# A change to a kernel

A Trainium2 kernel in Tile for eight cores. Each change is traced through the code before it is run; then its result is given, and at the end why.

## The inputs

From the reference program:

~~~python
D_MODEL = 1024
BATCH = 1
SEQ = 512
DEPTH = 2
GRID_W = 64
CTX_LEN = 256
HEAD_DIM = 64
FOURIER_GROUPS = 4
FOURIER_GROUP_DIM = 64
FOURIER_WIDTH = FOURIER_GROUPS * FOURIER_GROUP_DIM
RET_HEADS = 4
RET_DK = 64
RET_DV = 64
RET_QK_WIDTH = RET_HEADS * RET_DK
RET_WIDTH = RET_HEADS * RET_DV
RET_CHUNK = 128
ATT_HEADS = 8
ATT_KV_HEADS = 2
ATT_GROUP = ATT_HEADS // ATT_KV_HEADS
ATT_WIDTH = ATT_HEADS * HEAD_DIM
ATT_KV_WIDTH = ATT_KV_HEADS * HEAD_DIM
WINDOW = 128
ATT_BLOCK = 128
KEY_SPAN = ATT_BLOCK + 2 * WINDOW
D_MIX = FOURIER_WIDTH + RET_WIDTH + ATT_WIDTH
D_FF = 2816
N_MOD = 9
ROPE_BASE = 10000.0
ROPE_AXIS_PAIRS = HEAD_DIM // 4
NORM_EPS = 1e-6
NEG_INF = -1e30
IN_SIZES = (FOURIER_WIDTH, RET_QK_WIDTH, RET_QK_WIDTH, RET_WIDTH, RET_WIDTH, ATT_WIDTH, ATT_KV_WIDTH, ATT_KV_WIDTH)
IN_OFFSETS = tuple(int(o) for o in np.cumsum(IN_SIZES)[:-1])
D_IN = int(sum(IN_SIZES))
kernel_name = 'hybrid_fourier_retention_swa_macaron_dit'
def setup_float32(seed: int = 0) -> dict:
    key = jax.random.key(0)
    ks = jax.random.split(key, 16)
    nrm = jax.random.normal
    f32 = jnp.float32
    x = nrm(ks[0], (BATCH, SEQ, D_MODEL), f32)
    c = nrm(ks[1], (BATCH, D_MODEL), f32)
    ctx = nrm(ks[2], (BATCH, CTX_LEN, D_MODEL), f32)
    c_ctx = nrm(ks[3], (D_MODEL,), f32)
    norm_w = 1.0 + 0.05 * nrm(ks[4], (DEPTH, 3, D_MODEL), f32)
    w_ada = nrm(ks[5], (DEPTH, D_MODEL, N_MOD * D_MODEL), f32) * (0.5 * D_MODEL ** -0.5)
    b_ada = 0.02 * nrm(ks[6], (DEPTH, N_MOD * D_MODEL), f32)
    ffn_w_in = nrm(ks[7], (DEPTH, 2, D_MODEL, 2 * D_FF), f32) * (D_MODEL ** -0.5)
    ffn_w_out = nrm(ks[8], (DEPTH, 2, D_FF, D_MODEL), f32) * (D_FF ** -0.5)
    w_in = nrm(ks[9], (DEPTH, D_MODEL, D_IN), f32) * (D_MODEL ** -0.5)
    w_o = nrm(ks[10], (DEPTH, D_MIX, D_MODEL), f32) * (D_MIX ** -0.5)
    base_logit = jnp.asarray(np.log(2.0 ** (5.0 + np.arange(RET_HEADS)) - 1.0).astype(np.float32))
    ret_decay = base_logit[None, None, :] + 0.1 * nrm(ks[11], (DEPTH, 2, RET_HEADS), f32)
    ret_gn_w = 1.0 + 0.05 * nrm(ks[12], (DEPTH, RET_WIDTH), f32)
    attn_sink = 0.5 * nrm(ks[13], (DEPTH, ATT_HEADS), f32)
    final_norm_w = 1.0 + 0.05 * nrm(ks[14], (D_MODEL,), f32)
    return {'x': x, 'c': c, 'ctx': ctx, 'c_ctx': c_ctx, 'norm_w': norm_w, 'w_ada': w_ada, 'b_ada': b_ada,
            'ffn_w_in': ffn_w_in, 'ffn_w_out': ffn_w_out, 'w_in': w_in, 'w_o': w_o, 'ret_decay': ret_decay,
            'ret_gn_w': ret_gn_w, 'attn_sink': attn_sink, 'final_norm_w': final_norm_w}
def setup_float32(seed=0):
    import zlib
    import numpy as np
    out = dict(_drawn_inputs(seed))
    spreads = {}
    factors = {'ret_gn_w': 8.0, 'attn_sink': 44.893}
    for name, (base, spread) in spreads.items():
        noise = np.random.default_rng([zlib.crc32(name.encode()), seed]).standard_normal(out[name].shape)
        drawn = base * np.exp(spread * noise) if base else spread * noise
        out[name] = jnp.asarray(drawn.astype(out[name].dtype))
    for name, factor in factors.items():
        out[name] = (out[name] * factor).astype(out[name].dtype)
    return out
def setup_inputs():
    return {k: jnp.asarray(v).astype(jnp.bfloat16) for k, v in setup_float32(0).items()}
~~~

## The kernel

This version passes the check below. Parts that the changes do not touch are left out, as marked.

~~~python
import contextlib
import numpy as np
import ml_dtypes
from concourse import mybir, bass
from concourse.kernels.custom_comms.mesh import (
    tile_mesh_allgather_device,
    tile_mesh_einops_device,
)
BF = mybir.dt.bfloat16
F32 = mybir.dt.float32
I32 = mybir.dt.int32
ALU = mybir.AluOpType
ACT = mybir.ActivationFunctionType
AX = mybir.AxisListType
GROUP = [list(range(8))]
D_FF = 2816
FS = D_FF // 8
FT = [(0, 128), (128, 128), (256, 96)]
EPS = 1e-6
NEG = -1e30
RS_C = (0.37494554, -1.2510608, 1.8761166)
def input_shard_spec():
    return {}
def _tables():
# ... lines 25 to 41 left out
    t["cos"] = np.tile(np.cos(ang), (2, 1)).astype(b)
    t["sin"] = np.tile(np.sin(ang), (2, 1)).astype(b)
# ... lines 44 to 55 left out
    t["chan"] = np.tile(cs.reshape(128, 64), (4, 1)).astype(b)
# ... lines 57 to 65 left out
def kernel(tc, ins, outs):
    nc = tc.nc
    pid = nc.sync.partition_id()
    tabs = {k: nc.inline_tensor(v, name="tb_" + k) for k, v in _tables().items()}
    T = 32
    N = 256
    with contextlib.ExitStack() as es:
        P = lambda name, bufs=1, **kw: es.enter_context(tc.tile_pool(name=name, bufs=bufs, **kw))
        cst = P("cst")
        wp = P("wp")
        hp = P("hp")
        xp = P("xp")
        wk = P("wk", 1)
# ... lines 79 to 81 left out
        E = mybir.EngineType
        es.enter_context(tc.manual_schedule(engines={E.PE, E.DVE, E.Activation, E.SP}))
        last = {}
        def psum(shape, dt=F32):
            return pp.tile(shape, dt, tag="ps", name="ps")
        def mm(out, lhsT, rhs, start, stop):
            last["pe"] = nc.tensor.matmul(out, lhsT=lhsT, rhs=rhs, start=start, stop=stop)
            return last["pe"]
        slow = []
        def bleed(n=1):
            while n > 0 and slow:
                n -= 1
                for g in list(slow):
                    if next(g, slow) is slow:
                        slow.remove(g)
        def settle():
            while slow:
                bleed()
        class Woven:
            def __getattr__(self, name):
                op = getattr(nc.vector, name)
                def call(*a, **k):
                    r = op(*a, **k)
                    bleed()
                    return r
                return call
        V = Woven()
        def sync_after(inst, on):
            tc.add_manual_dep(
                inst.ins,
                on.ins.name,
                mybir.DependencyInfo(mybir.DependencyClass.Sync, mybir.DependencyReason.DATA),
                reason="pace",
            )
        def load(t, src):
            return nc.sync.dma_start(out=t, in_=src)
        def load2(t, src):
            return nc.scalar.dma_start(out=t, in_=src)
        queue = []
        def later(cost, t, src):
            queue.append((cost, t, src))
        def mark(name):
            queue.append(name)
        def pop():
            item = queue.pop(0)
            if isinstance(item, str):
                return 0.0
            cost, t, src = item
            if callable(t):
                t, src = t()
            sync_after(load(t, src), last["pe"])
            return cost
        debt = [0.0]
        def tick(budget=0.6):
            debt[0] += budget
            while queue and debt[0] > 0:
                debt[0] -= pop()
        def need(name):
            while name in queue:
                pop()
        dec = cst.tile([128, 4], BF, name="dec")
        rows = cst.tile([56, 128], BF, name="rows")
        rows2 = cst.tile([15, 128], BF, name="rows2")
        rows1 = cst.tile([19, 128], BF, name="rows1")
        r128 = lambda ap: ap.rearrange("(a b) -> a b", b=128)
        load2(rows1[0:8, :], r128(ins["c"][0]))
        load2(rows1[8:16, :], r128(ins["c_ctx"]))
        ident = cst.tile([128, 128], BF, name="ident")
        load2(ident[:], tabs["ident"][:, :])
        load2(rows[0:48, :], ins["norm_w"].rearrange("l n (a b) -> (l n a) b", b=128))
        load2(rows[48:56, :], r128(ins["final_norm_w"]))
        ada_groups = [(0, 0, 3, None), (0, 3, 6, 0), (1, 0, 3, 6), (1, 3, 3, 9), (1, 6, 3, 12)]
        wada = {}
        def ada_parts(gi):
            l, i0, n, r0 = ada_groups[gi]
            src = ins["w_ada"][l].rearrange("(k p) f -> p k f", p=128)[:, :, bass.ds(pid * (n * 128) + i0 * 1024, n * 128)]
            step = 4 if gi == 0 else 6 // n
            out = []
            for k in range(0, 8, step):
                def part(k=k):
                    if k == 0:
                        wada[gi] = wp.tile([128, 8, n * 128], BF, tag=("wada3", "wada6", "wada3", "wada6", "wada3")[gi], name="wada")
                    return wada[gi][:, k : k + step, :], src[:, k : k + step, :]
                out.append((0.6, part, None))
            return out
        load(rows1[16:19, :], r128(ins["b_ada"][0, bass.ds(pid * 384, 384)]))
        for c, f, _ in ada_parts(0):
            load(*f())
        xin = cst.tile([96, 1024], BF, name="xin")
        load(xin[64:96, :], ins["ctx"][0, bass.ds(pid * 32, 32), :])
        load(xin[0:32, :], ins["x"][0, bass.ds(pid * 32, 32), :])
        load(xin[32:64, :], ins["x"][0, bass.ds(pid * 32 + 256, 32), :])
        w1 = {}
        w2 = {}
        def ffn_parts(l, i):
            src = ins["ffn_w_in"][l, i].rearrange("(k p) f -> p k f", p=128)
            out = []
            for gu in range(2):
                for k in range(0, 8, 2):
                    def half(gu=gu, k=k):
                        if gu == 0 and k == 0:
                            w1[l, i] = wp.tile([128, 8, 2, FS], BF, tag="w1", name="w1", bufs=2)
                        return w1[l, i][:, k : k + 2, gu, :], src[:, k : k + 2, bass.ds(pid * FS + gu * D_FF, FS)]
                    out.append((0.55, half, None))
            for f, (o, n) in enumerate(FT):
                def part(f=f, o=o, n=n):
                    if f == 0:
                        w2[l, i] = wp.tile([128, 3, 1024], BF, tag="w2", name="w2", bufs=2)
                    return w2[l, i][0:n, f, :], ins["ffn_w_out"][l, i, bass.ds(pid * FS + o, n), :]
                out.append((0.8, part, None))
            return out
        wm = {}
        wo = {}
        def mix_parts(l):
            src = ins["w_in"][l].rearrange("(k p) f -> p k f", p=128)
            hd = pid // 2
            kv = pid // 4
            out = []
            for o, n, off in (
                (0, 64, pid * 64 + 1280),
                (64, 64, hd * 64 + 256),
                (128, 64, kv * 64 + 1792),
                (192, 64, hd * 64 + 512),
                (256, 64, hd * 64),
                (320, 32, pid * 32 + 1024),
                (352, 64, kv * 64 + 1920),
                (416, 32, pid * 32 + 768),
                (448, 32, hd * 128 + 800 - pid * 32),
            ):
                def part(o=o, n=n, off=off):
                    if o == 0:
                        wm[l] = wp.tile([128, 8, 480], BF, tag="wm", name="wm")
                    return wm[l][:, :, o : o + n], src[:, :, bass.ds(off, n)]
                out.append((0.75 if n == 64 else 0.45, part, None))
            for o, n, off in ((0, 64, pid * 64 + 512), (64, 32, pid * 32), (96, 32, pid * 32 + 256)):
                def part(o=o, n=n, off=off):
                    if o == 0:
                        wo[l] = wp.tile([128, 1024], BF, tag="wo", name="wo")
                    return wo[l][o : o + n, :], ins["w_o"][l, bass.ds(off, n), :]
                out.append((0.4 if n == 64 else 0.2, part, None))
            return out
        w00 = ffn_parts(0, 0)
        for c_, f, _ in w00[:4]:
            load(*f())
        load(
            dec[:].rearrange("p (a b) -> p a b", b=1),
            ins["ret_decay"].rearrange("l d h -> (l d) h")[:, bass.ds(pid // 2, 1)].partition_broadcast(128),
        )
        load(rows2[0:6, :], r128(ins["b_ada"][0, bass.ds(pid * 768 + 3072, 768)]))
        load(rows2[6:9, :], r128(ins["b_ada"][1, bass.ds(pid * 384, 384)]))
        load(rows2[9:12, :], r128(ins["b_ada"][1, bass.ds(pid * 384 + 3072, 384)]))
        load(rows2[12:15, :], r128(ins["b_ada"][1, bass.ds(pid * 384 + 6144, 384)]))
        tbl = {}
        def table(cost, name, src=None, shape=None, dt=BF):
            src = tabs[name][:, :] if src is None else src
            t = cst.tile(shape or [128, 128], dt, name="t_" + name)
            tbl[name] = t
            later(cost, t[:], src)
            return t
        ones = cst.tile([128, 128], BF, name="ones")
        nc.vector.memset(ones[:], 1.0)
        inv_d = cst.tile([128, 128], BF, name="inv_d")
        nc.vector.memset(inv_d[:], 1.0 / 1024)
        eps_hi = cst.tile([1, 96], BF, name="eps_hi")
        eps_lo = cst.tile([1, 96], BF, name="eps_lo")
        hi = float(np.float32(EPS).astype(ml_dtypes.bfloat16))
        nc.vector.memset(eps_hi[:], hi)
        nc.vector.memset(eps_lo[:], EPS - hi)
        dist = cst.tile([128, 1152], F32, name="dist")
        nc.gpsimd.iota(
            dist[:], pattern=[[1, 1152]], base=-384, channel_multiplier=-1, allow_small_or_imprecise_dtypes=True
        )
        cols1 = cst.tile([128, 19], F32, name="cols1")
        cth = cst.tile([128, 16], F32, name="cth")
        cond = cst.tile([128, 16], BF, name="cond")
        pst = psum([128, 19], BF)
        nc.tensor.transpose(pst[:], rows1[:], ident[0:19, 0:19])
        nc.vector.tensor_copy(cols1[:], pst[:])
        nc.scalar.activation(out=cth[:], in_=cols1[:, 0:16], func=ACT.Tanh, scale=0.5)
        dfw = cst.tile([128, 896], F32, name="dfw")
        drv = cst.tile([128, 896], F32, name="drv")
        d0 = dist[:, 0:896]
        nc.vector.tensor_scalar(out=dfw[:], in0=d0, scalar1=0.0, scalar2=1e30, op0=ALU.is_lt, op1=ALU.mult)
        nc.vector.tensor_scalar(out=cth[:], in0=cth[:], scalar1=0.5, scalar2=0.5, op0=ALU.mult, op1=ALU.add)
        nc.vector.tensor_tensor(out=cond[:], in0=cth[:], in1=cols1[:, 0:16], op=ALU.mult)
        nc.vector.tensor_scalar(out=drv[:], in0=d0, scalar1=0.0, scalar2=1e30, op0=ALU.is_gt, op1=ALU.mult)
        nc.vector.tensor_tensor(out=dfw[:], in0=dfw[:], in1=d0, op=ALU.max)
        nc.vector.scalar_tensor_tensor(out=drv[:], in0=d0, scalar=-1.0, in1=drv[:], op0=ALU.mult, op1=ALU.max)
        condv = cond[:].rearrange("p (c k) -> p k c", c=2)
        lg = cst.tile([128, 4], F32, name="lg")
        lgt = cst.tile([128, 4], F32, name="lgt")
        lga = cst.tile([128, 4], F32, name="lga")
        lg768 = cst.tile([128, 4], F32, name="lg768")
        nlg = cst.tile([128, 4], F32, name="nlg")
        cols = cst.tile([128, 56], F32, name="cols")
        cols2 = cst.tile([128, 15], F32, name="cols2")
        def log_decay_a():
            nc.scalar.activation(out=lga[:], in_=dec[:], func=ACT.Abs)
            nc.scalar.activation(out=lga[:], in_=lga[:], func=ACT.Exp, scale=-1.0)
        def log_decay_b():
            nc.scalar.activation(out=lga[:], in_=lga[:], func=ACT.Ln, bias=1.0)
            nc.scalar.activation(out=lgt[:], in_=lga[:], func=ACT.Tanh)
            p = psum([128, 15], BF)
            nc.tensor.transpose(p[:], rows2[:], ident[0:15, 0:15])
            nc.vector.tensor_copy(cols2[:], p[:])
            nc.vector.tensor_scalar(out=lgt[:], in0=dec[:], scalar1=0.0, scalar2=None, op0=ALU.min)
            nc.vector.tensor_tensor(out=lg[:], in0=lgt[:], in1=lga[:], op=ALU.subtract)
            nc.vector.tensor_scalar(out=lg[:], in0=lg[:], scalar1=-1e-20, scalar2=None, op0=ALU.min)
            nc.vector.tensor_scalar(out=lg768[:], in0=lg[:], scalar1=768.0, scalar2=None, op0=ALU.mult)
            nc.vector.tensor_scalar(out=nlg[:], in0=lg[:], scalar1=-1.0, scalar2=None, op0=ALU.mult)
        mods = {}
        def ada(gi):
            l, i0, n, r0 = ada_groups[gi]
            pm_ = psum([128, n, 2])
            for j in range(n):
                for k in range(8):
                    mm(pm_[:, j, :], wada[gi][:, k, j * 128 : (j + 1) * 128], condv[:, k, :], k == 0, k == 7)
            own = cst.tile([128, n, 2], F32, name="modown%d" % gi)
            own_i = nc.vector.tensor_tensor(
                out=own[:], in0=pm_[:], in1=(cols1[:, 16:19] if r0 is None else cols2[:, r0 : r0 + n]).unsqueeze(2).to_broadcast([128, n, 2]), op=ALU.add
            )
            allm = cst.tile([128, 8, n * 2], F32, name="modall%d" % gi)
            tile_mesh_allgather_device(
                tc, allm[:], own[:].rearrange("p a b -> p (a b)"), "R p f -> S p R f", replica_groups=GROUP
            )
            mv = allm[:].rearrange("p r (a c) -> p (r a) c", c=2)
            return own_i, (l, i0, n, mv)
        def ada_finish(state):
            l, i0, n, mv = state
            for i in range(n):
                src = mv[:, i * 8 : (i + 1) * 8, :].rearrange("p k c -> p c k")
                t = cst.tile([128, 2, 8], F32, name="mod%d_%d" % (l, i0 + i))
                kind = (i0 + i) % 3
                nrm = (i0 + i) // 3
                if kind == 1:
                    wv = cols[:, (l * 3 + nrm) * 8 : (l * 3 + nrm) * 8 + 8].unsqueeze(1).to_broadcast([128, 2, 8])
                    nc.vector.scalar_tensor_tensor(out=t[:], in0=src, scalar=1.0, in1=wv, op0=ALU.add, op1=ALU.mult)
                elif kind == 2 and nrm != 1:
                    nc.vector.tensor_scalar(out=t[:], in0=src, scalar1=0.25, scalar2=None, op0=ALU.mult)
                else:
                    nc.vector.tensor_copy(t[:], src)
                mods[l, i0 + i] = t
        CH = []
        for n_, (name, ci) in enumerate((("a", 0), ("b", 0), ("c", 1))):
            c = Obj()
            c.name, c.ci, c.slot = name, ci, n_
            c.h = hp.tile([128, 8, T], F32, name="h_" + name)
            CH.append(c)
        A, B, C = CH
        def load_h():
            sq = wk.tile([128, 8, 96], BF, tag="sq_all", name="sq")
            pxs = []
            for m0 in (0, 4):
                px = psum([128, 4, 96], BF)
                for m in range(4):
                    nc.tensor.transpose(px[:, m, :], xin[:, (m0 + m) * 128 : (m0 + m + 1) * 128], ident[0:96, 0:96])
                nc.scalar.activation(out=sq[:, m0 : m0 + 4, :], in_=px[:], func=ACT.Square)
                pxs.append(px)
            def keep():
                for m0, px in zip((0, 4), pxs):
                    for c in (C, A, B):
                        V.tensor_copy(c.h[:, m0 : m0 + 4, :], px[:, :, c.slot * 32 : c.slot * 32 + 32])
            return sq, keep
        def rsqrt_steps(v, y, shape, tag):
            yc = wk.tile(shape, F32, tag="nc" + tag, name="nc")
            t = wk.tile(shape, F32, tag="nt" + tag, name="nt")
            nc.vector.tensor_scalar(
                out=t[:].bitcast(I32), in0=v.bitcast(I32), scalar1=1, scalar2=-1, op0=ALU.arith_shift_right, op1=ALU.bitwise_xor
            )
            yield
            nc.vector.tensor_scalar(
                out=y.bitcast(I32), in0=t[:].bitcast(I32), scalar1=0x5F3759E0, scalar2=None, op0=ALU.add
            )
            yield
            nc.vector.tensor_tensor(out=t[:], in0=v, in1=y, op=ALU.mult)
            nc.vector.tensor_scalar(out=yc[:], in0=y, scalar1=RS_C[0], scalar2=None, op0=ALU.mult)
            yield
            nc.vector.tensor_tensor(out=t[:], in0=t[:], in1=y, op=ALU.mult)
            yield
            nc.vector.scalar_tensor_tensor(
                out=t[:], in0=t[:], scalar=RS_C[1] / RS_C[0], in1=t[:], op0=ALU.add, op1=ALU.mult
            )
            yield
            nc.vector.scalar_tensor_tensor(
                out=y, in0=t[:], scalar=RS_C[2] / RS_C[0], in1=yc[:], op0=ALU.add, op1=ALU.mult
            )
            yield
        def new_y(shape, tag):
            return wk.tile(shape, F32, tag="ny" + tag, name="ny")
        def square(c):
            sq = wk.tile([128, 8, T], BF, tag="sq" + c.name, name="sq")
            nc.scalar.activation(out=sq[:], in_=c.h[:], func=ACT.Square)
            return sq
        def mean_square(ps, sq):
            for m in range(8):
                mm(ps, inv_d[:], sq[:, m, :], m == 0, False)
            mm(ps, ones[0:1, :], eps_hi[:, 0 : ps.shape[1]], False, False)
            mm(ps, ones[0:1, :], eps_lo[:, 0 : ps.shape[1]], False, True)
        def modulate(c, l, nrm, ha, y):
            if ha is None:
                ha = wk.tile([128, 8, T], F32, tag="ha" + c.name, name="ha")
                a = mods[l, 3 * nrm + 1][:, c.ci, :].unsqueeze(2).to_broadcast([128, 8, T])
                nc.vector.tensor_tensor(out=ha[:], in0=c.h[:], in1=a, op=ALU.mult)
            s = mods[l, 3 * nrm][:, c.ci, :].unsqueeze(2).to_broadcast([128, 8, T])
            nc.vector.tensor_tensor(
                out=ha[:], in0=ha[:], in1=y.unsqueeze(1).to_broadcast([128, 8, T]), op=ALU.mult
            )
            xh = xp.tile([128, 8, T], BF, tag="xh" + c.name, name="xh")
            i = nc.vector.tensor_tensor(out=xh[:], in0=ha[:], in1=s, op=ALU.add)
            X = xp.tile([128, 8, 8 * T], BF, tag="X" + c.name, name="X")
            tile_mesh_allgather_device(
                tc, X[:], xh[:].rearrange("p a b -> p (a b)"), "R p f -> S p R f", replica_groups=GROUP, stream="ag"
            )
            c.X = X[:].rearrange("p r (k t) -> p k r t", k=8)
            return i
        def scatter(c, part):
            c.red = []
            for n, p in enumerate(part):
                w = 8 * T // len(part)
                red = xp.tile([128, w], BF, tag="red%d%s" % (n, c.name), name="red")
                reduce_scatter(red, p, n)
                c.red.append(red)
        def reduce_scatter(red, p, n):
            tile_mesh_einops_device(
                tc,
                red[:],
                p[:].rearrange("p s m t -> p s (m t)"),
                reduce="R p S f -> S p f",
                op=ALU.add,
                replica_groups=GROUP,
                stream="rs%d" % n if n else None,
            )
        def update(c):
            k = 8 // len(c.red)
            for n, red in enumerate(c.red):
                hv = c.h[:, n * k : n * k + k, :]
                nc.vector.tensor_tensor(out=hv, in0=hv, in1=red[:].rearrange("p (m t) -> p m t", m=k), op=ALU.add)
        state = {}
        def link_steps(c, l, nrm):
# ... lines 421 to 424 left out
            ha = wk.tile([128, 8, T], F32, tag="ha" + c.name, name="ha")
# ... lines 426 to 434 left out
            yield
        def ph1(c, l, nrm):
            state[c.name] = g = link_steps(c, l, nrm)
            next(g)
            next(g)
        def ph2(c, l, nrm):
            for _ in state.pop(c.name):
                pass
        evac_n = [0]
        def evac(out, in_, scale=None, act=None):
            if act is None:
                evac_n[0] += 1
                act = evac_n[0] % 2
            if act:
                return nc.scalar.activation(out=out, in_=in_, func=ACT.Copy, scale=1.0 if scale is None else scale)
            if scale is None:
                return nc.vector.tensor_copy(out, in_)
            return nc.vector.tensor_scalar(out=out, in0=in_, scalar1=scale, scalar2=None, op0=ALU.mult)
        def evac_part(c, part, po, m, l, mod, dve=(1, 4, 6)):
            g = mods[l, mod][:, c.ci, m : m + 1]
            k = 8 // len(part)
            evac(part[m // k][:, :, m % k, :], po.rearrange("p (s t) -> p s t", s=8), g, act=m not in dve)
        def new_part(c, n=1):
            return [xp.tile([128, 8, 8 // n, T], BF, tag="part%s%d%d" % (c.name, n, x), name="part") for x in range(n)]
        def ffn(c, l, i, mod, pieces=1, dve=(), early=False):
            acts = []
            for f, (o, n) in enumerate(FT):
                pg = psum([128, N])
                pu = psum([128, N])
                th = wk.tile([128, N], F32, tag="th", bufs=2, name="th")
                for k in range(8):
                    mm(pg[0:n, :], w1[l, i][:, k, 0, o : o + n], c.X[:, k], k == 0, k == 7)
                if early and f == 0:
                    yield
                nc.scalar.activation(out=th[0:n, :], in_=pg[0:n, :], func=ACT.Tanh, scale=0.5)
                sg = wk.tile([128, N], F32, tag="sg", bufs=2, name="sg")
                V.scalar_tensor_tensor(
                    out=sg[0:n, :], in0=th[0:n, :], scalar=1.0, in1=pg[0:n, :], op0=ALU.add, op1=ALU.mult
                )
                for k in range(8):
                    mm(pu[0:n, :], w1[l, i][:, k, 1, o : o + n], c.X[:, k], k == 0, k == 7)
                a = wk.tile([128, N], BF, tag="act%d" % f, bufs=2, name="act")
                V.tensor_tensor(out=a[0:n, :], in0=sg[0:n, :], in1=pu[0:n, :], op=ALU.mult)
                acts.append(a)
                yield
            part = new_part(c, pieces)
            def down(po, m, fs):
                for f in fs:
                    n = FT[f][1]
                    mm(po, w2[l, i][0:n, f, m * 128 : (m + 1) * 128], acts[f][0:n, :], f == 0, f == 2)
            po = [psum([128, N]) for _ in range(3)]
            for m in range(3):
                down(po[m][:], m, (0, 1))
            for m in range(3):
                down(po[m][:], m, (2,))
                evac_part(c, part, po[m][:], m, l, mod, dve)
            yield
            for m in range(3, 8):
                po = psum([128, N])
                down(po[:], m, (0, 1, 2))
                evac_part(c, part, po[:], m, l, mod, dve)
                if m in (5, 7):
                    yield
            scatter(c, part)
        def holder(nt, name):
            o = Obj()
            o.name, o.nt, o.N = name, nt, nt * 128
            return o
        def open_mix(o, l, need_out):
            o.V = wk.tile([128, o.nt, 128], BF, tag="V" + o.name, name="V")
            o.K = wk.tile([128, o.N], BF, tag="K" + o.name, name="K")
            if need_out:
                o.Q = wk.tile([128, o.N], BF, tag="Q" + o.name, name="Q")
                o.f = wk.tile([64, o.N], BF, tag="f" + o.name, name="f")
                o.gate = wk.tile([32, o.N], F32, tag="gt" + o.name, name="gt")
                o.Y = wk.tile([128, o.N], BF, tag="Y" + o.name, name="Y")
        def tileproj(c, l, c0, n):
            p = psum([128, N])
            for k in range(8):
                mm(p[0:n, :], wm[l][:, k, c0 : c0 + n], c.X[:, k], k == 0, k == 7)
            return p
        def qk(c, o, off, l, nm):
# ... lines 517 to 523 left out
            raw = wk.tile([128, N], BF, tag="raw" + nm, name="raw")
            nc.scalar.activation(out=raw[:], in_=p[:], func=ACT.Copy, scale=sc)
            def rotate():
                p2 = psum([128, N])
                mm(p2[:], tbl["perm"][:], raw[:], True, True)
                t1 = wk.tile([128, N], BF, tag="rp1", bufs=2, name="rp1")
                t2 = wk.tile([128, N], BF, tag="rp2", bufs=2, name="rp2")
                V.tensor_tensor(out=t1[:], in0=raw[:], in1=tbl["cos"][:, cs], op=ALU.mult)
                V.tensor_tensor(out=t2[:], in0=p2[:], in1=tbl["sin"][:, cs], op=ALU.mult)
                V.tensor_tensor(out=dst[:, cs], in0=t1[:], in1=t2[:], op=ALU.add)
            return rotate
        def values(c, o, off, l):
            p = tileproj(c, l, 352, 128)
            vt = wk.tile([128, N], BF, tag="vt", bufs=2, name="vt")
            nc.scalar.copy(out=vt[:], in_=p[:])
            def turn():
                pv = psum([128, 2, 128], BF)
                for tt in range(2):
                    nc.tensor.transpose(pv[:, tt, :], vt[:, tt * 128 : (tt + 1) * 128], ident[:])
                nc.scalar.copy(out=o.V[:, off // 128 : off // 128 + 2, :], in_=pv[:])
            return turn
        def fgate(c, o, off, l):
            cs = slice(off, off + N)
            p = tileproj(c, l, 256, 96)
            nc.scalar.copy(out=o.f[:, cs], in_=p[0:64, :])
            th = wk.tile([32, N], F32, tag="gth", name="gth")
            nc.scalar.activation(out=th[:], in_=p[64:96, :], func=ACT.Tanh, scale=0.5)
            def gate():
                V.scalar_tensor_tensor(
                    out=o.gate[:, cs], in0=th[:], scalar=1.0, in1=p[64:96, :], op0=ALU.add, op1=ALU.mult
                )
            return gate
        def four_chan(o):
            nt = o.nt
            pa = psum([128, nt, 64])
            for tt in range(nt):
                mm(pa[:, tt, :], o.f[:, tt * 128 : (tt + 1) * 128], tbl["chan"][:], True, True)
            o.a = wk.tile([128, nt, 64], BF, tag="fa" + o.name, name="fa")
            nc.scalar.copy(out=o.a[:], in_=pa[:])
        def four_seq(o, lo, hi):
            n, nt = o.N, o.nt
            py = psum([32, hi - lo])
            for tt in range(nt):
                mm(py[:], o.a[:, tt, 0:32], tbl["c%d" % n][:, tt, lo:hi], tt == 0, False)
                mm(py[:], o.a[:, tt, 32:64], tbl["s%d" % n][:, tt, lo:hi], False, tt == nt - 1)
            nc.scalar.copy(out=o.Y[64:96, lo:hi], in_=py[:])
        def ret_mm(q, half, tiles, l):
# ... lines 571 to 574 left out
            def decay():
                for x, (kg, j) in enumerate(tiles):
                    W, u = (wlat[l], 384 - 128 * j) if kg is q else (wctx[l], 128 - 128 * j)
                    u += half * n
                    key = (kg.name, j)
                    if key not in q.sds:
                        q.sds[key] = wk.tile([128, 512], BF, tag="sd%d" % len(q.sds), name="sd"), kg, j
                    sd = q.sds[key][0]
                    V.tensor_tensor(out=sd[:, half * n : half * n + n], in0=ps[:, x, :], in1=W[:, u : u + n], op=ALU.mult)
            return decay
        def ret_out(q, tiles):
# ... lines 586 to 592 left out
            def steps():
                tag = q.name + str(tiles[0])
                st = wk.tile([128, nt, 6], F32, tag="bst" + tag, name="bst")
                mv = wk.tile([128, nt, 2], F32, tag="bmv" + tag, name="bmv")
                v = wk.tile([128, nt], F32, tag="gv" + tag, name="gv")
                on = wk.tile([128, nt, 32], BF, tag="on" + tag, name="on")
# ... lines 599 to 635 left out
        def att_s(q, cx, b, l):
# ... lines 637 to 639 left out
            ps = pb.tile([128, 1024], F32, tag="big", name="big")
# ... lines 641 to 652 left out
            mm(ps[:, 512:768], qs, cx.K[0:64, :], True, True)
            mm(ps[:, 768:769], ones[0:1, :], sinkr[0:1, l : l + 1], True, True)
            tiles += [(512 + 128 * j, cx, j) for j in range(cx.nt)]
            o.tiles = tiles
            nm = wk.tile([128, 1], F32, tag="nm", bufs=3, name="nm")
            V.tensor_reduce(out=nm[:], in_=ps[:, off:769], axis=AX.X, op=ALU.max, negate=True)
            o.pr = wk.tile([128, 776], BF, tag="pr", bufs=3, name="pr")
            o.den = wk.tile([128, 1], F32, tag="den", bufs=3, name="den")
            nc.scalar.activation(out=o.pr[:, off:769], in_=ps[:, off:769], func=ACT.Exp, bias=nm[:], accum_out=o.den[:])
            return o
        def att_p(o):
            V.reciprocal(o.den[:], o.den[:])
            dg = wk.tile([128, 128], BF, tag="dg", bufs=2, name="dg")
            V.tensor_scalar(out=dg[:], in0=ident[:], scalar1=o.den[:], scalar2=None, op0=ALU.mult)
            nt = len(o.tiles)
            o.pt = wk.tile([128, 5, 128], BF, tag="pt", bufs=2, name="pt")
            for s in range(0, nt, 4):
                e = min(s + 4, nt)
                pz = psum([128, 4, 128])
                for n in range(s, e):
                    c0 = o.tiles[n][0]
                    mm(pz[:, n - s, :], o.pr[:, c0 : c0 + 128], dg[:], True, True)
                nc.scalar.copy(out=o.pt[:, s:e, :], in_=pz[:, 0 : e - s, :])
        py = {}
        def att_o(o):
            if o.b % 2 == 0:
                py[0] = py_.tile([64, 256], F32, tag="py", name="py")
            x = o.b % 2
            for n, (c0, kg, j) in enumerate(o.tiles):
                mm(py[0][:, x * 128 : x * 128 + 128], kg.V[:, j, 0:64], o.pt[:, n, :], n == 0, n == len(o.tiles) - 1)
            if x == 1:
                nc.scalar.copy(out=o.q.Y[0:64, (o.b - 1) * 128 : (o.b + 1) * 128], in_=py[0][:])
        def out_proj(c, Yv, l):
            part = new_part(c)
            for m in range(8):
                po = psum([128, N])
                mm(po[:], wo[l][:, m * 128 : (m + 1) * 128], Yv, True, True)
                evac_part(c, part, po[:], m, l, 5, dve=(1, 3, 6))
            scatter(c, part)
        order = [C, A, B]
        own_i, st0 = ada(0)
        sq, keep = load_h()
        ps = psum([128, 96])
        mean_square(ps[:], sq)
        pre = new_y([128, 96], "all")
        slow.append(rsqrt_steps(ps[:], pre[:], [128, 96], "all"))
        bleed()
        keep()
        p = psum([128, 56], BF)
        nc.tensor.transpose(p[:], rows[:], ident[0:56, 0:56])
        nc.vector.tensor_copy(cols[:], p[:])
        settle()
        log_decay_a()
        for c_, f, _ in w00[4:8]:
            sync_after(load(*f()), own_i)
        ada_finish(st0)
        marks = [modulate(c, 0, 0, None, pre[:, c.slot * 32 : c.slot * 32 + 32]) for c in order]
        log_decay_b()
        for c_, f, _ in w00[8:]:
            sync_after(load(*f()), marks[0])
        kk = lambda n: tabs[n][:, :].rearrange("(k p) f -> p k f", p=128)
        queue.extend(ada_parts(1))
        mark("ada1")
        table(0.2, "perm")
# ... lines 717 to 720 left out
        gnw_b = cst.tile([32, 2], BF, name="gnw_b")
        for l in range(2):
            later(0.1, gnw_b[:, l : l + 1], ins["ret_gn_w"][l, bass.ds(pid * 32, 32)].rearrange("(a b) -> a b", b=1))
        sinkr = cst.tile([1, 2], BF, name="sinkr")
        later(0.1, sinkr[:], ins["attn_sink"].rearrange("l h -> h l")[bass.ds(pid, 1), :])
        table(0.2, "mprev")
        table(0.2, "mnext")
        mark("att")
        table(0.1, "chan", src=tabs["chan"][bass.ds(pid * 64, 64), :], shape=[64, 64])
        for name in ("c512", "s512"):
            tbl[name] = cst.tile([128, 4, 512], BF, name="t_" + name)
# ... lines 732 to 737 left out
        for g, name in (
            (ffn_parts(0, 1), "ffn01"),
            (ada_parts(2), "ada2"),
            (ada_parts(3), "ada3"),
            (ffn_parts(1, 0), "ffn10"),
            (ada_parts(4), "ada4"),
            (mix_parts(1), "mix1"),
            (ffn_parts(1, 1), "ffn11"),
# ... lines 746 to 748 left out
        gnw = cst.tile([32, 2], F32, name="gnw")
        wlat = [cst.tile([128, 896], BF, name="wlat%d" % l) for l in range(2)]
        wctx = [cst.tile([128, 640], BF, name="wctx%d" % l) for l in range(2)]
        def decay_tables(l):
            f, r = lg[:, 2 * l : 2 * l + 1], lg[:, 2 * l + 1 : 2 * l + 2]
            a, b = wlat[l], wk.tile([128, 896], BF, tag="wtmp", name="wtmp")
            nc.scalar.activation(out=a[:], in_=dfw[:], func=ACT.Exp, scale=f)
            nc.scalar.activation(out=b[:], in_=drv[:], func=ACT.Exp, scale=r)
            yield
            nc.vector.tensor_tensor(out=a[:], in0=a[:], in1=b[:], op=ALU.add)
            a, b = wctx[l], wk.tile([128, 640], BF, tag="wtmp", name="wtmp")
            nc.scalar.activation(out=a[:], in_=dist[:, 512:1152], func=ACT.Exp, scale=f)
            nc.scalar.activation(
                out=b[:],
                in_=dist[:, 512:1152],
                func=ACT.Exp,
                scale=nlg[:, 2 * l + 1 : 2 * l + 2],
                bias=lg768[:, 2 * l + 1 : 2 * l + 2],
            )
            yield
            nc.vector.tensor_tensor(out=a[:], in0=a[:], in1=b[:], op=ALU.add)
            yield
        def run(gen, hooks=None, budget=0.6, start=0):
            hooks = hooks or {}
            for n, _ in enumerate(gen, start):
                tick(budget)
                for f in hooks.get(n, ()):
                    f()
        D = lambda f, *a: (lambda: f(*a))
        def link(c, l, nrm):
            return {2: [D(ph1, c, l, nrm)], 3: [D(ph2, c, l, nrm)]}
        def merge(*hs):
            out = {}
            for h in hs:
                for k, v in h.items():
                    out.setdefault(k, []).extend(v)
            return out
        tk = lambda b=1.0: tick(b)
        dt = [decay_tables(0), decay_tables(1)]
        nx = lambda k: lambda: next(dt[k], None)
        sts = []
        l = 0
        run(ffn(C, 0, 0, 2), {0: [nx(0)], 1: [nx(0)], 2: [nx(0)]}, budget=0.8)
        need("ada1")
        hooks = {0: [lambda: sts.append(ada(1)[1])], 2: [lambda: ada_finish(sts[0])]}
        run(ffn(A, 0, 0, 2), merge(hooks, {3: [D(ph1, C, 0, 1)], 4: [D(ph2, C, 0, 1)]}), budget=0.8)
        hooks = {0: [nx(1)], 1: [nx(1)], 2: [nx(1)]}
        run(ffn(B, 0, 0, 2), merge(hooks, link(A, 0, 1)), budget=0.8)
        def mixer(l, both):
            need("mix%d" % l)
            need("att")
            LO, CO = holder(4, "l"), holder(2, "c")
# ... lines 801 to 803 left out
            S = lambda q, b: att_s(q, CO, b, l)
# ... lines 805 to 811 left out
            if both:
                c0 = S(CO, 0)
                gate = fgate(C, CO, 0, l)
                tk()
                sc = ret_mm(CO, 0, [(CO, 0), (CO, 1)], l)
            rq = qk(A, LO, 0, l, "Q")
            tk()
            vC()
            if both:
                att_p(c0)
                c1 = S(CO, 1)
                gate()
                sc()
            rk = qk(A, LO, 0, l, "K")
            tk()
            rq()
            if both:
                att_o(c0)
                ret_out(CO, [0, 1])
                ph1(B, l, 1)
                slow.insert(0, state.pop(B.name))
            vA = values(A, LO, 0, l)
            tk()
# ... lines 835 to 943 left out
        gC = mixer(0, True)
        hooks = {1: [D(ph1, A, 0, 2)], 2: [D(ph2, A, 0, 2), D(need, "ada2"), lambda: sts.append(ada(2)[1])]}
        run(gC, merge(hooks, {4: [D(ph1, B, 0, 2)], 5: [D(ph2, B, 0, 2)]}), start=1)
        hooks = {0: [lambda: ada_finish(sts[1])], 1: [D(need, "ada3"), lambda: sts.append(ada(3)[1])]}
        run(ffn(A, 0, 1, 8), merge(hooks, link(C, 1, 0)))
        hooks = {0: [lambda: ada_finish(sts[2])]}
# ... lines 950 to 958 left out
        for c, tags in ((A, (("wada6", 1), ("wada3", 1))), (B, (("wm", 1), ("w1", 2)))):
            allo[c.slot] = [wp.tile([32, 8, 512], BF, tag=t, name="allo", bufs=b) for t, b in tags]
        def last_steps(c):
            k = 8 // len(c.red)
            sq = wk.tile([128, 8, T], BF, tag="sq" + c.name, name="sq")
            hb = xp.tile([128, 8, T], BF, tag="xh" + c.name, name="hb")
# ... lines 965 to 984 left out
            own = [xp.tile([32, 512], BF, tag="own%d" % x + c.name, name="own") for x in range(2)]
# ... lines 986 to 997 left out
        gA, gB = last_steps(A), last_steps(B)
        run(ffn(B, 1, 1, 8, pieces=2, dve=(1, 4, 6)), {3: [lambda: next(gA)], 5: [lambda: next(gA)]})
        next(gA, None)
        for _ in gB:
            pass
~~~

## The check

Each version is built for the chip and then run in the instruction-level simulator with its race detector on. The run must end, and the outputs must be finite and agree with the reference within bounds. A version can fail by a data race, a semaphore race, a deadlock, NaN or inf, wrong values, a read of memory that it has not written, or a refusal by the build. The simulator fills memory that was never written with NaN and refuses most reads of bytes that still belong to an earlier tile. Tile gives a tile its slot at its first write; tiles of one tag take their slots in the order in which the code first writes them, while other ready work may be reordered; a deadlock over slots is found when the kernel is built.

## Change 1, to the kernel above

~~~diff
--- before.py
+++ after.py
@@ -142,21 +142,43 @@
         dec = cst.tile([128, 4], BF, name="dec")
         rows = cst.tile([56, 128], BF, name="rows")
         rows2 = cst.tile([15, 128], BF, name="rows2")
-        rows1 = cst.tile([19, 128], BF, name="rows1")
+        rows1 = cst.tile([20, 128], BF, name="rows1")
         r128 = lambda ap: ap.rearrange("(a b) -> a b", b=128)
         load2(rows1[0:8, :], r128(ins["c"][0]))
         load2(rows1[8:16, :], r128(ins["c_ctx"]))
         ident = cst.tile([128, 128], BF, name="ident")
         load2(ident[:], tabs["ident"][:, :])
-        load2(rows[0:48, :], ins["norm_w"].rearrange("l n (a b) -> (l n a) b", b=128))
-        load2(rows[48:56, :], r128(ins["final_norm_w"]))
+        load(rows1[19:20, :], ins["norm_w"][0, 0:1, bass.ds(pid * 128, 128)])
+        load(rows1[16:19, :], ins["b_ada"][0, 0:3072].rearrange("(j f) -> j f", f=1024)[:, bass.ds(pid * 128, 128)])
+        xfull, xsl = {}, {}
+        def first_input(slot):
+            src = ins["ctx"][0, :, :] if slot == 2 else ins["x"][0, slot * 256 : slot * 256 + 256, :]
+            src = src.rearrange("(t p) f -> p t f", p=128)
+            xfull[slot] = wk.tile([128, 2, 1024], BF, tag="xfull", bufs=3, name="xfull")
+            xsl[slot] = cst.tile([128, 2, 128], BF, name="xsl%d" % slot)
+            return [
+                (xfull[slot][:, 0, :], src[:, 0, :]),
+                (xfull[slot][:, 1, :], src[:, 1, :]),
+                (xsl[slot][:], src[:, :, bass.ds(pid * 128, 128)]),
+            ]
+        for t, s in first_input(2):
+            load(t, s)
         ada_groups = [(0, 0, 3, None), (0, 3, 6, 0), (1, 0, 3, 6), (1, 3, 3, 9), (1, 6, 3, 12)]
         wada = {}
         def ada_parts(gi):
             l, i0, n, r0 = ada_groups[gi]
             src = ins["w_ada"][l].rearrange("(k p) f -> p k f", p=128)[:, :, bass.ds(pid * (n * 128) + i0 * 1024, n * 128)]
-            step = 4 if gi == 0 else 6 // n
+            step = 6 // n
             out = []
+            if gi == 0:
+                src = ins["w_ada"][l].rearrange("(k p) f -> p k f", p=128)
+                for j in range(3):
+                    def part(j=j):
+                        if j == 0:
+                            wada[gi] = wp.tile([128, 8, n * 128], BF, tag="wada3", name="wada")
+                        return wada[gi][:, :, j * 128 : j * 128 + 128], src[:, :, bass.ds(pid * 128 + j * 1024, 128)]
+                    out.append((0.6, part, None))
+                return out
             for k in range(0, 8, step):
                 def part(k=k):
                     if k == 0:
@@ -164,13 +186,9 @@
                     return wada[gi][:, k : k + step, :], src[:, k : k + step, :]
                 out.append((0.6, part, None))
             return out
-        load(rows1[16:19, :], r128(ins["b_ada"][0, bass.ds(pid * 384, 384)]))
-        for c, f, _ in ada_parts(0):
+        wada0 = ada_parts(0)
+        for c_, f, _ in wada0[:2]:
             load(*f())
-        xin = cst.tile([96, 1024], BF, name="xin")
-        load(xin[64:96, :], ins["ctx"][0, bass.ds(pid * 32, 32), :])
-        load(xin[0:32, :], ins["x"][0, bass.ds(pid * 32, 32), :])
-        load(xin[32:64, :], ins["x"][0, bass.ds(pid * 32 + 256, 32), :])
         w1 = {}
         w2 = {}
         def ffn_parts(l, i):
@@ -221,12 +239,13 @@
                 out.append((0.4 if n == 64 else 0.2, part, None))
             return out
         w00 = ffn_parts(0, 0)
-        for c_, f, _ in w00[:4]:
-            load(*f())
         load(
             dec[:].rearrange("p (a b) -> p a b", b=1),
             ins["ret_decay"].rearrange("l d h -> (l d) h")[:, bass.ds(pid // 2, 1)].partition_broadcast(128),
         )
+        load(*wada0[2][1]())
+        for c_, f, _ in w00[:4]:
+            load(*f())
         load(rows2[0:6, :], r128(ins["b_ada"][0, bass.ds(pid * 768 + 3072, 768)]))
         load(rows2[6:9, :], r128(ins["b_ada"][1, bass.ds(pid * 384, 384)]))
         load(rows2[9:12, :], r128(ins["b_ada"][1, bass.ds(pid * 384 + 3072, 384)]))
@@ -251,22 +270,15 @@
         nc.gpsimd.iota(
             dist[:], pattern=[[1, 1152]], base=-384, channel_multiplier=-1, allow_small_or_imprecise_dtypes=True
         )
-        cols1 = cst.tile([128, 19], F32, name="cols1")
+        cols1 = cst.tile([128, 20], F32, name="cols1")
         cth = cst.tile([128, 16], F32, name="cth")
         cond = cst.tile([128, 16], BF, name="cond")
-        pst = psum([128, 19], BF)
-        nc.tensor.transpose(pst[:], rows1[:], ident[0:19, 0:19])
+        pst = psum([128, 20], BF)
+        nc.tensor.transpose(pst[:], rows1[:], ident[0:20, 0:20])
         nc.vector.tensor_copy(cols1[:], pst[:])
         nc.scalar.activation(out=cth[:], in_=cols1[:, 0:16], func=ACT.Tanh, scale=0.5)
-        dfw = cst.tile([128, 896], F32, name="dfw")
-        drv = cst.tile([128, 896], F32, name="drv")
-        d0 = dist[:, 0:896]
-        nc.vector.tensor_scalar(out=dfw[:], in0=d0, scalar1=0.0, scalar2=1e30, op0=ALU.is_lt, op1=ALU.mult)
         nc.vector.tensor_scalar(out=cth[:], in0=cth[:], scalar1=0.5, scalar2=0.5, op0=ALU.mult, op1=ALU.add)
         nc.vector.tensor_tensor(out=cond[:], in0=cth[:], in1=cols1[:, 0:16], op=ALU.mult)
-        nc.vector.tensor_scalar(out=drv[:], in0=d0, scalar1=0.0, scalar2=1e30, op0=ALU.is_gt, op1=ALU.mult)
-        nc.vector.tensor_tensor(out=dfw[:], in0=dfw[:], in1=d0, op=ALU.max)
-        nc.vector.scalar_tensor_tensor(out=drv[:], in0=d0, scalar=-1.0, in1=drv[:], op0=ALU.mult, op1=ALU.max)
         condv = cond[:].rearrange("p (c k) -> p k c", c=2)
         lg = cst.tile([128, 4], F32, name="lg")
         lgt = cst.tile([128, 4], F32, name="lgt")
@@ -275,6 +287,14 @@
         nlg = cst.tile([128, 4], F32, name="nlg")
         cols = cst.tile([128, 56], F32, name="cols")
         cols2 = cst.tile([128, 15], F32, name="cols2")
+        dfw = cst.tile([128, 896], F32, name="dfw")
+        drv = cst.tile([128, 896], F32, name="drv")
+        def distances():
+            d0 = dist[:, 0:896]
+            nc.vector.tensor_scalar(out=dfw[:], in0=d0, scalar1=0.0, scalar2=1e30, op0=ALU.is_lt, op1=ALU.mult)
+            nc.vector.tensor_scalar(out=drv[:], in0=d0, scalar1=0.0, scalar2=1e30, op0=ALU.is_gt, op1=ALU.mult)
+            nc.vector.tensor_tensor(out=dfw[:], in0=dfw[:], in1=d0, op=ALU.max)
+            nc.vector.scalar_tensor_tensor(out=drv[:], in0=d0, scalar=-1.0, in1=drv[:], op0=ALU.mult, op1=ALU.max)
         def log_decay_a():
             nc.scalar.activation(out=lga[:], in_=dec[:], func=ACT.Abs)
             nc.scalar.activation(out=lga[:], in_=lga[:], func=ACT.Exp, scale=-1.0)
@@ -304,6 +324,8 @@
             tile_mesh_allgather_device(
                 tc, allm[:], own[:].rearrange("p a b -> p (a b)"), "R p f -> S p R f", replica_groups=GROUP
             )
+            if gi == 0:
+                return own, own_i, allm[:].rearrange("p r (a c) -> p a c r", c=2)
             mv = allm[:].rearrange("p r (a c) -> p (r a) c", c=2)
             return own_i, (l, i0, n, mv)
         def ada_finish(state):
@@ -329,19 +351,17 @@
             CH.append(c)
         A, B, C = CH
         def load_h():
-            sq = wk.tile([128, 8, 96], BF, tag="sq_all", name="sq")
             pxs = []
             for m0 in (0, 4):
                 px = psum([128, 4, 96], BF)
                 for m in range(4):
                     nc.tensor.transpose(px[:, m, :], xin[:, (m0 + m) * 128 : (m0 + m + 1) * 128], ident[0:96, 0:96])
-                nc.scalar.activation(out=sq[:, m0 : m0 + 4, :], in_=px[:], func=ACT.Square)
                 pxs.append(px)
             def keep():
                 for m0, px in zip((0, 4), pxs):
                     for c in (C, A, B):
                         V.tensor_copy(c.h[:, m0 : m0 + 4, :], px[:, :, c.slot * 32 : c.slot * 32 + 32])
-            return sq, keep
+            return None, keep
         def rsqrt_steps(v, y, shape, tag):
             yc = wk.tile(shape, F32, tag="nc" + tag, name="nc")
             t = wk.tile(shape, F32, tag="nt" + tag, name="nt")
@@ -689,27 +709,78 @@
                 mm(po[:], wo[l][:, m * 128 : (m + 1) * 128], Yv, True, True)
                 evac_part(c, part, po[:], m, l, 5, dve=(1, 3, 6))
             scatter(c, part)
-        order = [C, A, B]
-        own_i, st0 = ada(0)
-        sq, keep = load_h()
-        ps = psum([128, 96])
-        mean_square(ps[:], sq)
-        pre = new_y([128, 96], "all")
-        slow.append(rsqrt_steps(ps[:], pre[:], [128, 96], "all"))
-        bleed()
-        keep()
-        p = psum([128, 56], BF)
-        nc.tensor.transpose(p[:], rows[:], ident[0:56, 0:56])
-        nc.vector.tensor_copy(cols[:], p[:])
-        settle()
-        log_decay_a()
+        def first_norm(c):
+            xf, xs = xfull[c.slot], xsl[c.slot]
+            v = wk.tile([128, 2], F32, tag="fv", bufs=2, name="fv")
+            junk = [wk.tile([128, 1024], BF, tag="junk%d" % t, name="junk") for t in range(2)]
+            nc.scalar.activation(out=junk[0][:], in_=xf[:, 0, :], func=ACT.Square, scale=1 / 32, accum_out=v[:, 0:1])
+            nc.scalar.activation(out=junk[1][:], in_=xf[:, 1, :], func=ACT.Square, scale=1 / 32, accum_out=v[:, 1:2])
+            yield
+            nc.vector.tensor_scalar(out=v[:], in0=v[:], scalar1=EPS, scalar2=None, op0=ALU.add)
+            y = new_y([128, 2], "first")
+            for _ in rsqrt_steps(v[:], y[:], [128, 2], "first"):
+                yield
+            sc = wk.tile([128, 2, 128], BF, tag="fsc", bufs=2, name="fsc")
+            for t in range(2):
+                nc.vector.tensor_scalar(out=sc[:, t, :], in0=xs[:, t, :], scalar1=y[:, t : t + 1], scalar2=None, op0=ALU.mult)
+            yield
+            pt = psum([128, 2, 128], BF)
+            for t in range(2):
+                nc.tensor.transpose(pt[:, t, :], sc[:, t, :], ident[:])
+            yield
+            xh = xp.tile([128, 256], BF, tag="xh" + c.name, name="xh")
+            c.first = nc.vector.tensor_scalar(
+                out=xh[:],
+                in0=pt[:].rearrange("p a b -> p (a b)"),
+                scalar1=a_own[:, c.ci : c.ci + 1],
+                scalar2=own0[:, 0, c.ci : c.ci + 1],
+                op0=ALU.mult,
+                op1=ALU.add,
+            )
+            X = xp.tile([128, 8, 256], BF, tag="X" + c.name, name="X")
+            tile_mesh_allgather_device(tc, X[:], xh[:], "R p f -> S p R f", replica_groups=GROUP, stream="ag")
+            c.X = X[:]
+            yield
+        def finish(g):
+            for _ in g:
+                pass
+        gC = first_norm(C)
+        next(gC)
+        own0, own_i, mod0 = ada(0)
+        a_own = cst.tile([128, 2], F32, name="a_own")
+        for _ in range(8):
+            next(gC)
+        nc.vector.tensor_scalar(
+            out=a_own[:], in0=own0[:, 1, :], scalar1=1.0, scalar2=cols1[:, 19:20], op0=ALU.add, op1=ALU.mult
+        )
+        finish(gC)
         for c_, f, _ in w00[4:8]:
             sync_after(load(*f()), own_i)
-        ada_finish(st0)
-        marks = [modulate(c, 0, 0, None, pre[:, c.slot * 32 : c.slot * 32 + 32]) for c in order]
+        for t, s in first_input(0):
+            sync_after(load(t, s), own_i)
+        xin = cst.tile([96, 1024], BF, name="xin")
+        for c_, f, _ in w00[8:]:
+            sync_after(load(*f()), C.first)
+        for t, s in first_input(1):
+            sync_after(load(t, s), C.first)
+        sync_after(load(xin[64:96, :], ins["ctx"][0, bass.ds(pid * 32, 32), :]), C.first)
+        load(xin[0:32, :], ins["x"][0, bass.ds(pid * 32, 32), :])
+        load(xin[32:64, :], ins["x"][0, bass.ds(pid * 32 + 256, 32), :])
+        load(rows[0:48, :], ins["norm_w"].rearrange("l n (a b) -> (l n a) b", b=128))
+        load(rows[48:56, :], r128(ins["final_norm_w"]))
+        log_decay_a()
         log_decay_b()
-        for c_, f, _ in w00[8:]:
-            sync_after(load(*f()), marks[0])
+        distances()
+        def first_rest():
+            _, keep = load_h()
+            keep()
+            p = psum([128, 56], BF)
+            nc.tensor.transpose(p[:], rows[:], ident[0:56, 0:56])
+            nc.vector.tensor_copy(cols[:], p[:])
+        def first_gate():
+            t = cst.tile([128, 2, 8], F32, name="mod0_2")
+            nc.vector.tensor_scalar(out=t[:], in0=mod0[:, 2], scalar1=0.25, scalar2=None, op0=ALU.mult)
+            mods[0, 2] = t
         kk = lambda n: tabs[n][:, :].rearrange("(k p) f -> p k f", p=128)
         queue.extend(ada_parts(1))
         mark("ada1")
@@ -788,11 +859,21 @@
         nx = lambda k: lambda: next(dt[k], None)
         sts = []
         l = 0
-        run(ffn(C, 0, 0, 2), {0: [nx(0)], 1: [nx(0)], 2: [nx(0)]}, budget=0.8)
+        gA, gB = first_norm(A), first_norm(B)
+        run(
+            ffn(C, 0, 0, 2),
+            {0: [lambda: next(gA), lambda: finish(gA)], 1: [first_gate]},
+            budget=0.4,
+        )
         need("ada1")
-        hooks = {0: [lambda: sts.append(ada(1)[1])], 2: [lambda: ada_finish(sts[0])]}
-        run(ffn(A, 0, 0, 2), merge(hooks, {3: [D(ph1, C, 0, 1)], 4: [D(ph2, C, 0, 1)]}), budget=0.8)
-        hooks = {0: [nx(1)], 1: [nx(1)], 2: [nx(1)]}
+        hooks = {
+            0: [lambda: next(gB), lambda: finish(gB)],
+            1: [first_rest, lambda: sts.append(ada(1)[1])],
+            3: [lambda: ada_finish(sts[0]), D(ph1, C, 0, 1)],
+            4: [D(ph2, C, 0, 1)],
+        }
+        run(ffn(A, 0, 0, 2), hooks, budget=0.8)
+        hooks = {0: [nx(0), nx(0), nx(0)], 1: [nx(1), nx(1)], 5: [nx(1)]}
         run(ffn(B, 0, 0, 2), merge(hooks, link(A, 0, 1)), budget=0.8)
         def mixer(l, both):
             need("mix%d" % l)
~~~

### Trace

1. Hunks in order.
 - `rows1` grows to 20 partitions. The `rows` loads leave this place. New `xfull` (wk, tag "xfull", bufs=3, [128,2,1024] BF) and `xsl` (cst, [128,2,128]).
 - `ada_parts(0)`: three parts with columns `pid * 128 + j * 1024`, tag "wada3".
 - SP load order; early `xin` loads leave.
 - `cols1`/`pst` 20 wide; `dfw`/`drv` move into `distances()`.
 - `ada(0)` returns `own`, `own_i` and a view of `allm`.
 - `load_h` loses its squares.
 - `first_norm` replaces `modulate` for the first norm, with tags fv, junk0/1, nyfirst, ncfirst, ntfirst, fsc, xh*, X* and one "ps" tile.
 - Later loads, `first_rest`, `first_gate`.
 - Hooks and budget of the first three `ffn` runs.

2. `rows1`. Rows 0:8 and 8:16 come from the ACT queue, 16:19 and 19:20 from SP. All 20 are written before `nc.tensor.transpose(pst[:], rows1[:], ident[0:20, 0:20])`. The `b_ada` source is viewed (3,1024) and cut at pid*128: row 16+j holds bias j, features pid*128..+127. Row 19 is `norm_w[0,0]` at the same features. Every `pid` offset is on `nc.sync`, the engine that produced `pid`; ACT keeps only static sources. This closes.

3. Does `ada(0)` still match weight and bias? Part j writes `wada[0][:, :, j*128 : j*128+128]` from columns `pid*128 + j*1024`. The matmul for j gives `pm_[p, j, c]` = modulation j, feature pid*128+p, and `cols1[:, 16:19]` adds bias j at that feature. Part 0 creates the tile; parts 0 and 1 load early, part 2 after `dec`, all before `ada(0)`. The gather gives `allm[p, r, a*2+c]`, feature r*128+p. The view `"p r (a c) -> p a c r"` at `[:, 2]` is [128,2,8], which is what `evac_part` indexes as `[:, c.ci, m:m+1]`. Agreed.

4. Who now needs `mods[0,0]` and `mods[0,1]`? `ada_finish(st0)` made them, and the only printed user with nrm 0 of layer 0 was the removed `modulate(c, 0, 0, ...)`. `mods[0,2]` is set by `first_gate` at hook 1 of the C run. `ffn` yields 0, 1, 2 after its three activations and reads `mods[l, mod]` only after yield 2. In time.

5. `first_norm(C)` by hand. Yield 1 comes after the two squares. The next eight `next` calls give six `rsqrt_steps` yields, then the yield after `sc`, then the one after the transposes. `a_own` is then written, and `finish(gC)` reads it in `xh`. A count of 7 or 9 would misplace `a_own`; 1+6+1+1 = 9 matches 1+8. `own0` is bound before those calls.

6. Arithmetic. Square with scale 1/32 sums x²/1024, the mean square. `accum_out` writes F32 `v[:, t]`, as `att_s` writes `o.den` unseeded; `+EPS` follows. Then rstd·x per token, transpose to features × tokens, and `*(1+scale)*norm_w + shift` per partition. The scalars `a_own[:, ci]` and `own0[:, 0, ci]` are both F32; the Trainium skill requires two [P,1] scalars of one instruction to share a dtype. One tensor input comes from PSUM (`pt`) and the output is SBUF. Legal. The extra bf16 rounding of `sc` is one more 2^-9 step, small beside other bf16 stages.

7. Does the token order of `X` change? Formerly `c.X` ran r,t with token r*32+t inside the 256. Now `xh` column t*128+p is token t*128+p, with sources `x[slot*256 : +256]` or ctx. `c.X[:, k]` is [128,256], feature k*128+p, same token order. `xin` still takes pid*32 and pid*32+256 rows, so the residual and the scatter agree.

8. `c.h` is now written in `first_rest`, hook 1 of the A run. Is any reader earlier? The C run and its `scatter` touch only parts and `red`. `ph1(C,0,1)` is at hook 3 of the A run, after `keep`. `link_steps` is partly left out, but it is not started before that hook. `cols` is written in the same `first_rest`; `ada_finish(sts[0])` at hook 3 follows, and precedes `ph1` in the list. `cols2` comes from `log_decay_b()` before `ada(1)`.

9. Slot reuse. `xfull` has three tiles and three slots. `fv` has two: B's squares wait for C's last read of `v`, long past. nyfirst and `fsc` are released by the tensor_scalars and transposes of the previous chain; gA and gB each run whole inside one hook. "ps": `pt` is written after `pg`/`pu` of f=0 have their readers issued and is read within the same hook; px, px, p and `pm_` in hook 1 are read before further tiles pile up, except both px, held together as before. `pp`'s bufs is on a left-out line, but no tile here waits for a later PE instruction.

10. Could SP close a cycle? Order: xC, wada parts, `dec`, w1; w00[4:8] after `own_i`; `first_input(0)`; w00[8:] after `C.first`; `first_input(1)`; `xin`; `rows`. `own_i` needs wada, `rows1` and ident; `C.first` needs xfull[2], xsl[2] and `a_own`. All are issued before the waits. No cycle.

11. Budget. The C run pops 6×0.4 = 2.4, about four of `ada1`'s eight 0.6 parts, and `need("ada1")` pops the rest. Before, 6×0.8 = 4.8 covered all eight. Both leave the queue just past "ada1" with debt near 0, so later loads start at the same place up to a float residue of one item.

12. Decay tables. `distances()` precedes any `nx`. At B's hook 0 `nx(0)` runs three times; `nx(1)` runs at 1, 1 and 5. Yield 5 exists (m=7), so the final add on `wctx[1]` is issued. `wtmp` has one slot; each new write follows the add that read the old one. `wlat[0]` and `wctx[0]` are complete before `mixer(0, True)`.

13. Space. Added: 12 KiB xfull, 4 KiB junk, 1 KiB fsc, 0.75 to 1.5 KiB xsl; removed about 2.6 KiB. Growth is about 15 KiB a partition. The total cannot be formed, as helper buffers and several tiles are unprinted; the printed tiles come to roughly 185 KiB before growth, under 208. This stays the open point.

14. Gather order: ada0, C, A, scatter C, B, ada1, the next X of C, scatter A, the same on all cores. Each X slot is first used once here, and the next X of C follows C's matmuls.

15. Weighing. No fault is found in the printed lines. The riskiest new access is `xh` reading `a_own`, closed by the eight-yield count in step 5; the residual risk is SBUF space from step 13. The forecast is a pass.

Verdict before the run: it passes the check (chance of passing: 72 in 100).

### Result

The version passed the check.

## Why change 1 passed

A near version read memory that it had not written, or went out of bounds:

~~~text
concourse.bass_interp.WorkerFailure: Worker process crashed during simulation: 1 (exit code 1), 2 (exit code 1), 3 (exit code 1), 4 (exit code 1), 5 (exit code 1), 7 (exit code 1), 8 (exit code 1)
Worker 1 raised RuntimeError: Attempt to read data for sbuf tensor a_own_222 (id: 40) accessed memory that's uninitialized
(The other workers' errors are in this exception's `raised`, and on stderr.)
~~~

From that version to this one:

~~~diff
--- before.py
+++ after.py
@@ -749,5 +749,5 @@
         own0, own_i, mod0 = ada(0)
         a_own = cst.tile([128, 2], F32, name="a_own")
-        for _ in range(9):
+        for _ in range(8):
             next(gC)
         nc.vector.tensor_scalar(
~~~

The change splits the first norm into a generator so that `a_own` can be computed while its steps run. The place most easily broken is the count that advances `gC`. `first_norm` yields once after the squares, six times from `rsqrt_steps`, once after `sc` and once after the transposes: nine yields before the `xh` instruction.

One `next(gC)` stands before `ada(0)`, so `for _ in range(8):` stops at the ninth yield. The `nc.vector.tensor_scalar` that writes `a_own` is then emitted, and `finish(gC)` emits `xh`, which reads `scalar1=a_own[:, c.ci : c.ci + 1]`.

The near version differs only in `range(9)`. Its ninth step runs past the transposes and emits `xh` and the gather before the write of `a_own`. Its message names that tile: "sbuf tensor a_own_222 (id: 40) accessed memory that's uninitialized".

The deciding rule comes from the code and the message: dependencies follow the order in which the code emits instructions, so a read emitted before the only write has no writer to wait for. The chains of A and B start later and find `a_own` written.

On a chip. No chip run of this version is shown, and a pass in the simulator leaves that open.

The trace in hindsight. Step 5 decided it: 1+6+1+1 = 9 yields against 1+8 steps, and it named 9 as a count that would misplace `a_own`.

Its words "A count of 7 or 9 would misplace `a_own`" are false for 7: one `next` before the loop plus seven stops at the eighth yield, after `sc`; `finish(gC)` then emits the transposes and `xh`, still after the write of `a_own`. Only 9 or more breaks it (7 not run).

Step 13 left the space total open; the build and run settle that it fits. Its range for `xsl` is loose: three tiles of 2×128 bf16 values are 1.5 KiB a partition, so its own figures give a growth nearer 16 KiB than 15. Step 9 rested on the left-out `pp` line and step 8 on `link_steps`; the pass settles both for the simulator.

To carry over. Where a change interleaves a generator with other emitted code by a fixed number of `next` calls, count every yield, nested ones included, and check that each tile read after the stopping yield is written before the generator resumes.
